# Move the activation transposes of the retention, mLSTM and first MLP slices from TensorE to VectorE 32×32 block transposes with SBUF-to-SBUF DMAs

A Trainium2 kernel in Tile, reviewed for correctness before it was run.

## The reference

~~~python
import math
import jax
import jax.numpy as jnp
from jax import lax
import numpy as np
D_MODEL = 2048
BATCH = 1
SEQ = 256
DEPTH = 2
CHUNK = 128
EPS = 1e-6
D_FF = 4 * D_MODEL
N_RET_LAYERS = (DEPTH + 1) // 2
N_MLSTM_LAYERS = DEPTH // 2
RET_HEADS = D_MODEL // 256
RET_DK = D_MODEL // RET_HEADS
RET_QK = RET_HEADS * RET_DK
RET_V = 2 * D_MODEL
RET_DV = RET_V // RET_HEADS
RET_IN = 2 * RET_QK + 2 * RET_V
ROPE_BASE = 10000.0
ML_HEADS = 8
ML_QK = D_MODEL // 2
ML_DQK = ML_QK // ML_HEADS
ML_V = D_MODEL
ML_DV = ML_V // ML_HEADS
ML_IN = 2 * ML_QK + 2 * ML_V + 2 * ML_HEADS
GATE_SOFTCAP = 15.0
kernel_name = "hybrid_retention_mlstm_sqrelu_sandwich"
def rms_norm(x, g):
    xf = x.astype(jnp.float32)
    y = xf * lax.rsqrt(jnp.mean(xf * xf, axis=-1, keepdims=True) + EPS)
    return (y * g.astype(jnp.float32)).astype(x.dtype)
def rotary(t, cos, sin):
    t1, t2 = jnp.split(t, 2, axis=-1)
    return jnp.concatenate([t1 * cos - t2 * sin, t2 * cos + t1 * sin], axis=-1)
def to_chunks(t):
    b, s, h, d = t.shape
    return t.reshape(b, s // CHUNK, CHUNK, h, d).transpose(1, 0, 3, 2, 4)
def gate_chunks(t):
    b, s, h = t.shape
    return t.reshape(b, s // CHUNK, CHUNK, h).transpose(1, 0, 3, 2)
def from_chunks(t):
    nc, b, h, c, d = t.shape
    return t.transpose(1, 0, 3, 2, 4).reshape(b, nc * c, h, d)
def retention(h, w_in, w_out, cos, sin):
    b, s, _ = h.shape
    proj = h @ w_in
    q, k, v, g = jnp.split(proj, [RET_QK, 2 * RET_QK, 2 * RET_QK + RET_V], axis=-1)
    q = rotary(q.reshape(b, s, RET_HEADS, RET_DK).astype(jnp.float32), cos, sin)
    k = rotary(k.reshape(b, s, RET_HEADS, RET_DK).astype(jnp.float32), cos, sin) * (RET_DK ** -0.5)
    v = v.reshape(b, s, RET_HEADS, RET_DV).astype(jnp.float32)
    log_gamma = jnp.log1p(-jnp.power(2.0, -5.0 - jnp.arange(RET_HEADS, dtype=jnp.float32)))
    idx = jnp.arange(CHUNK, dtype=jnp.float32)
    rel = idx[:, None] - idx[None, :]
    decay = jnp.where(rel >= 0, jnp.exp(jnp.maximum(rel, 0.0) * log_gamma[:, None, None]), 0.0)
    xi = jnp.exp((idx + 1.0) * log_gamma[:, None])[..., None]
    zeta = jnp.exp((CHUNK - 1.0 - idx) * log_gamma[:, None])[..., None]
    g_chunk = jnp.exp(CHUNK * log_gamma)[:, None, None]
    def step(state, xs):
        qc, kc, vc = xs
        scores = jnp.einsum('bhnd,bhmd->bhnm', qc, kc) * decay
        inner = jnp.einsum('bhnm,bhme->bhne', scores, vc)
        cross = jnp.einsum('bhnd,bhde->bhne', qc, state) * xi
        new_state = state * g_chunk + jnp.einsum('bhmd,bhme->bhde', kc * zeta, vc)
        return new_state, inner + cross
    state0 = jnp.zeros((b, RET_HEADS, RET_DK, RET_DV), jnp.float32)
    _, y = lax.scan(step, state0, (to_chunks(q), to_chunks(k), to_chunks(v)))
    y = from_chunks(y)
    mu = jnp.mean(y, axis=-1, keepdims=True)
    var = jnp.mean(jnp.square(y - mu), axis=-1, keepdims=True)
    y = ((y - mu) * lax.rsqrt(var + EPS)).reshape(b, s, RET_V).astype(h.dtype)
    return (jax.nn.silu(g) * y) @ w_out
def mlstm(h, w_in, b_gate, norm_g, w_out):
    b, s, _ = h.shape
    proj = h @ w_in
    q, k, v, o, gates = jnp.split(
        proj, [ML_QK, 2 * ML_QK, 2 * ML_QK + ML_V, 2 * ML_QK + 2 * ML_V], axis=-1)
    gates = gates.astype(jnp.float32) + b_gate.astype(jnp.float32)
    gates = GATE_SOFTCAP * jnp.tanh(gates / GATE_SOFTCAP)
    i_log = gates[..., :ML_HEADS]
    f_log = jax.nn.log_sigmoid(gates[..., ML_HEADS:])
    q = q.reshape(b, s, ML_HEADS, ML_DQK).astype(jnp.float32)
    k = k.reshape(b, s, ML_HEADS, ML_DQK).astype(jnp.float32) * (ML_DQK ** -0.5)
    v = v.reshape(b, s, ML_HEADS, ML_DV).astype(jnp.float32)
    causal = jnp.tril(jnp.ones((CHUNK, CHUNK), dtype=bool))
    def step(carry, xs):
        c_st, n_st, m_st = carry
        qc, kc, vc, ic, fc = xs
        bcum = jnp.cumsum(fc, axis=-1)
        d_log = bcum[..., :, None] - bcum[..., None, :] + ic[..., None, :]
        d_log = jnp.where(causal, d_log, -jnp.inf)
        inter_log = bcum + m_st[..., None]
        m_out = jnp.maximum(inter_log, jnp.max(d_log, axis=-1))
        d_w = jnp.exp(d_log - m_out[..., None])
        inter_w = jnp.exp(inter_log - m_out)
        scores = jnp.einsum('bhnd,bhsd->bhns', qc, kc) * d_w
        num = jnp.einsum('bhns,bhse->bhne', scores, vc) \
            + inter_w[..., None] * jnp.einsum('bhnd,bhde->bhne', qc, c_st)
        den = jnp.sum(scores, axis=-1) + inter_w * jnp.einsum('bhnd,bhd->bhn', qc, n_st)
        h_out = num / jnp.maximum(jnp.abs(den), jnp.exp(-m_out))[..., None]
        b_tot = bcum[..., -1]
        w_log = b_tot[..., None] - bcum + ic
        m_new = jnp.maximum(b_tot + m_st, jnp.max(w_log, axis=-1))
        w_s = jnp.exp(w_log - m_new[..., None])
        carry_decay = jnp.exp(b_tot + m_st - m_new)
        kw = kc * w_s[..., None]
        c_new = carry_decay[..., None, None] * c_st + jnp.einsum('bhsd,bhse->bhde', kw, vc)
        n_new = carry_decay[..., None] * n_st + jnp.sum(kw, axis=2)
        return (c_new, n_new, m_new), h_out
    carry0 = (jnp.zeros((b, ML_HEADS, ML_DQK, ML_DV), jnp.float32),
              jnp.zeros((b, ML_HEADS, ML_DQK), jnp.float32),
              jnp.zeros((b, ML_HEADS), jnp.float32))
    _, y = lax.scan(step, carry0, (to_chunks(q), to_chunks(k), to_chunks(v),
                                   gate_chunks(i_log), gate_chunks(f_log)))
    y = from_chunks(y)
    y = y * lax.rsqrt(jnp.mean(y * y, axis=-1, keepdims=True) + EPS)
    y = (y.reshape(b, s, ML_V) * norm_g.astype(jnp.float32)).astype(h.dtype)
    return (y * jax.nn.sigmoid(o)) @ w_out
def sqrelu_mlp(h, w1, w2):
    return jnp.square(jax.nn.relu(h @ w1)) @ w2
def setup_inputs(seed: int = 0) -> dict:
    key = jax.random.key(seed)
    ks = jax.random.split(key, 12)
    f32 = jnp.float32
    x = jax.random.normal(ks[0], (BATCH, SEQ, D_MODEL), f32)
    positions = jnp.broadcast_to(jnp.arange(SEQ, dtype=jnp.int32), (BATCH, SEQ))
    norm_g = 1.0 + 0.05 * jax.random.normal(ks[1], (DEPTH, 4, D_MODEL), f32)
    ret_w_in = jax.random.normal(ks[2], (N_RET_LAYERS, D_MODEL, RET_IN), f32) * D_MODEL ** -0.5
    ret_w_out = jax.random.normal(ks[3], (N_RET_LAYERS, RET_V, D_MODEL), f32) * RET_V ** -0.5
    mlstm_w_in = jax.random.normal(ks[4], (N_MLSTM_LAYERS, D_MODEL, ML_IN), f32) * D_MODEL ** -0.5
    i_bias = 0.1 * jax.random.normal(ks[5], (N_MLSTM_LAYERS, ML_HEADS), f32)
    f_bias = jnp.linspace(3.0, 6.0, ML_HEADS, dtype=f32)[None, :] \
        + 0.1 * jax.random.normal(ks[6], (N_MLSTM_LAYERS, ML_HEADS), f32)
    mlstm_b_gate = jnp.concatenate([i_bias, f_bias], axis=-1)
    mlstm_norm_g = 1.0 + 0.05 * jax.random.normal(ks[7], (N_MLSTM_LAYERS, ML_V), f32)
    mlstm_w_out = jax.random.normal(ks[8], (N_MLSTM_LAYERS, ML_V, D_MODEL), f32) * ML_V ** -0.5
    mlp_w1 = jax.random.normal(ks[9], (DEPTH, D_MODEL, D_FF), f32) * D_MODEL ** -0.5
    mlp_w2 = jax.random.normal(ks[10], (DEPTH, D_FF, D_MODEL), f32) * D_FF ** -0.5
    return {"x": x, "positions": positions, "norm_g": norm_g,
            "ret_w_in": ret_w_in, "ret_w_out": ret_w_out,
            "mlstm_w_in": mlstm_w_in, "mlstm_b_gate": mlstm_b_gate,
            "mlstm_norm_g": mlstm_norm_g, "mlstm_w_out": mlstm_w_out,
            "mlp_w1": mlp_w1, "mlp_w2": mlp_w2}
def reference(x, positions, norm_g, ret_w_in, ret_w_out, mlstm_w_in, mlstm_b_gate,
              mlstm_norm_g, mlstm_w_out, mlp_w1, mlp_w2):
    inv_freq = jnp.power(ROPE_BASE, -jnp.linspace(0.0, 1.0, RET_DK // 2, dtype=jnp.float32))
    ang = positions.astype(jnp.float32)[..., None, None] * inv_freq
    cos, sin = jnp.cos(ang), jnp.sin(ang)
    for i in range(DEPTH):
        g = norm_g[i]
        h = rms_norm(x, g[0])
        if i % 2 == 0:
            j = i // 2
            y = retention(h, ret_w_in[j], ret_w_out[j], cos, sin)
        else:
            j = i // 2
            y = mlstm(h, mlstm_w_in[j], mlstm_b_gate[j], mlstm_norm_g[j], mlstm_w_out[j])
        x = x + rms_norm(y, g[1])
        y = sqrelu_mlp(rms_norm(x, g[2]), mlp_w1[i], mlp_w2[i])
        x = x + rms_norm(y, g[3])
    return x
_drawn_inputs = setup_inputs
def setup_inputs(seed=0):
    import zlib
    import numpy as np
    out = dict(_drawn_inputs(seed))
    spreads = {}
    factors = {}
    for name, (base, spread) in spreads.items():
        noise = np.random.default_rng([zlib.crc32(name.encode()), seed]).standard_normal(out[name].shape)
        drawn = base * np.exp(spread * noise) if base else spread * noise
        out[name] = jnp.asarray(drawn.astype(out[name].dtype))
    for name, factor in factors.items():
        out[name] = (out[name] * factor).astype(out[name].dtype)
    return out
~~~

## The kernel before

This version passed the check below.

Parts that the change does not touch are left out, as marked.

~~~python
from contextlib import ExitStack
import numpy as np
import concourse.bass as bass
import concourse.tile as tile
from concourse import mybir
from concourse.masks import make_identity
from concourse._compat import with_exitstack
F32 = mybir.dt.float32
F32R = mybir.dt.float32r
BF16 = mybir.dt.bfloat16
I32 = mybir.dt.int32
AF = mybir.ActivationFunctionType
ALU = mybir.AluOpType
AX = mybir.AxisListType
PSUM = bass.MemoryType.PSUM
P = 128
D = 2048
KT = D // P
S = 256
EPS = 1e-6
MAGIC = 12582912.0
TWO_PI = float(np.float32(2.0 * np.pi))
HALF = float(np.float32(0.49999997))
KA = 2
KB = 2 * KA
UN = 4 // KA
CE = KA * 512
KG = 4 * KA
SPLIT = 9
RAW = 4
# ... lines 31 to 34 left out
NV = 11
NG = 3
PACE = 1.5
X0 = 9
XN = 1
WARM = 14
EARLY = 4
RH, RV = 8, 4096
MV, MG = 2048, 6144
# ... lines 44 to 52 left out
def trunk(ctx, tc, x, xt, positions, gcols, grows, w_rqk, w_rvg, w_ro, w_mqk, w_mvo, w_mg, b_gate,
          mg_cols, w_mo, w1a, w1b, w2, inv_freq, decay, out):
    nc = tc.nc
    const = ctx.enter_context(tc.tile_pool(name="const", bufs=1))
    wp = ctx.enter_context(tc.tile_pool(name="wp", bufs=SPLIT))
    work = ctx.enter_context(tc.tile_pool(name="work", bufs=1))
    small = ctx.enter_context(tc.tile_pool(name="small", bufs=3))
    dram = ctx.enter_context(tc.tile_pool(name="dram", bufs=1, space=bass.MemoryType.DRAM))
    psA = ctx.enter_context(tc.tile_pool(name="psA", bufs=4, space=PSUM))
    psB = ctx.enter_context(tc.tile_pool(name="psB", bufs=4, space=PSUM))
    gc_0 = const.tile([P, KT], F32, name="gc_0")
    nc.scalar.dma_start(out=gc_0, in_=gcols[:, 0:KT])
    gc_sb = const.tile([P, 2, 4, KT], F32, name="gc_sb")
    nc.gpsimd.dma_start(out=gc_sb.rearrange("p a b k -> p (a b k)"), in_=gcols)
    ident = const.tile([P, P], F32, name="ident")
    make_identity(nc, ident)
    neg_half = const.tile([P, 4], F32, name="neg_half")
    nc.gpsimd.memset(neg_half, -0.5)
    ones = const.tile([P, 2, 2, 2], F32, name="ones")
    nc.gpsimd.memset(ones, 1.0)
    x_sb = const.tile([P, 2, D], F32, name="x_sb")
    yacc = const.tile([P, 2, D], F32, name="yacc")
    hT_room = const.tile([P, 128 + KT * 2 * S], F32R, name="hT")
    hT = hT_room[:, 72:72 + KT * 2 * S].rearrange("p (k s) -> p k s", s=2 * S)
    rs = const.tile([P, 2, 2], F32, name="rs")
    rrow = const.tile([P, S], F32, name="rrow")
    xt_sb = [work.tile([P, KT // 2, S], F32, tag="zT", name="xt_sb", bufs=2) for _ in range(2)]
# ... lines 80 to 84 left out
    mg_sb = const.tile([P, KT], F32, name="mg_sb")
    nc.gpsimd.dma_start(out=mg_sb, in_=mg_cols)
    bg_sb = const.tile([8, 2], F32, name="bg_sb")
# ... lines 88 to 97 left out
    due = []
    def later(delay, fn):
        due.append((now[0] + delay, fn))
    def load_w(w):
        return lambda raw, queue: queue.dma_start(out=raw, in_=w)
    def mm_a(ps, xt, kt0, t, w, first, last, cols=slice(0, 512)):
        wh = w[0].rearrange("p (t c) -> p t c", c=512)
        wl = w[1].rearrange("p (t c) -> p t c", c=512)
        for i in range(KA):
# ... lines 107 to 110 left out
            nc.tensor.matmul(ps, xl, wh[:, i, cols], start=False, stop=last and i == KA - 1)
    def upper_b(ps, xt, kt0, wh, first, last):
        wh = wh.rearrange("p (t c) -> p t c", c=256)
        for i in range(KB):
            for j in range(2):
                nc.tensor.matmul(ps[j], wh[:, i, j * P:(j + 1) * P], xt[:, kt0 + i, :],
                                 start=first and i == 0, stop=last and i == KB - 1)
    def lower_b(ps, xt, kt0, wl):
        wl = wl.rearrange("p (t c) -> p t c", c=256)
        for i in range(KB):
            for j in range(2):
                nc.tensor.matmul(ps[j][:, 0:S], wl[:, i, j * P:(j + 1) * P], xt[:, kt0 + i, 0:S],
                                 start=False, stop=False)
    def halves(dst, ps):
        nc.scalar.copy(dst, ps[:, S:2 * S])
        nc.vector.tensor_tensor(dst, ps[:, 0:S], dst, op=ALU.add)
    def acc_tile():
        return psA.tile([P, 512], F32, tag="acc", name="acc")
    def block_a(w, evac, skew=False, before=None, tile=acc_tile):
        n = KT // KA
        ids = [chunk(load_w(w[c])) for c in range(n)]
        box = {}
        def part(t, c, ws):
            if c == 0:
                box[t] = tile()
# ... lines 136 to 186 left out
    def block_b(w, evac, between={}):
# ... lines 188 to 191 left out
        for k, turn in enumerate(turns):
# ... lines 193 to 205 left out
            if k in between:
                step(lambda ws, f=between[k]: f())
    def out_slice(w, zt, first, between={}):
        for nb in range(4):
            box = {}
# ... lines 211 to 229 left out
    def out_last(w, zt, layer, which, gcol, final):
        ids = [[chunk(load_w(w[nb, c])) for c in range(UN)] for nb in range(4)]
        state = {"ps": {}, "ss": {}}
        def finish(t, i, lo, hi):
            last = hi == D
            if last:
                pre = small.tile([P, 1], F32, tag="v", name="pre")
# ... lines 237 to 245 left out
            else:
                square_sum(y, ss)
                m = small.tile([P, 1], F32, tag="m", name="m")
                nc.vector.scalar_tensor_tensor(m, ss, 1.0 / D, pre, op0=ALU.mult, op1=ALU.add)
                r = small.tile([P, 1], F32, tag="r", name="r")
# ... lines 251 to 253 left out
        def piece(ts, i, lo, hi):
            nb, cols = lo // 512, slice(lo % 512, (hi - 1) % 512 + 1)
            for c in range(UN):
                def go(ws, c=c):
                    z = zt()
                    if lo == 0 and c == 0:
                        if 0 in ts:
                            load_rows(state, layer, which)
                        for t in ts:
                            state["ss"][t] = small.tile([P, 5], F32, tag="ss", name="ss")
# ... lines 264 to 278 left out
    def load_rows(state, layer, which):
        rows = []
        for i, tag in enumerate(("vh", "vb")):
            r = work.tile([P, 1032 if tag == "vh" else 1024], F32, tag=tag, name="rows")
# ... lines 283 to 286 left out
        state["rows"] = rows
    def split_scaled(src, r, h, l):
        nc.scalar.mul(h, src, r)
        nc.vector.scalar_tensor_tensor(l, src, r, h.bitcast(F32), op0=ALU.mult, op1=ALU.subtract)
    def weigh(ps, w, j):
        pt = work.tile([P, 384], F32, tag="rs", name="pt")
        nc.vector.tensor_tensor(pt, ps, w, op=ALU.mult)
        h = work.tile([P, 384], F32R, tag="s%d" % j, name="pth")
        l = work.tile([P, 384], F32R, tag="s%d" % (2 + j), name="ptl")
        nc.scalar.copy(h, pt)
        nc.vector.tensor_tensor(l, pt, h.bitcast(F32), op=ALU.subtract)
        return h, l
    def mm_pv(ps, pt, sl, vh, vl, first, last):
        nc.tensor.matmul(ps, pt[0][:, sl], vh, start=first, stop=False)
        nc.tensor.matmul(ps, pt[0][:, sl], vl, start=False, stop=False)
        nc.tensor.matmul(ps, pt[1][:, sl], vh, start=False, stop=last)
    def warm_up():
        a = small.tile([P, 1], F32, tag="v", name="warm")
        nc.vector.memset(a, 0.0)
        nc.scalar.mul(a, a, 1.0)
        b = work.tile([P, 512], BF16, tag="rc", name="idle")
        nc.vector.memset(b, 0.0)
        ps = psA.tile([P, 512], F32, tag="acc", name="idle_ps")
        for _ in range(WARM):
            nc.tensor.matmul(ps, b[:, 0:P], b, start=True, stop=True)
    def square_sum(src, acc):
        junk = work.tile([P, 512], BF16, tag="rc", name="junk")
        nc.scalar.activation(junk[:, 0:src.shape[-1]], src, AF.Square, accum_out=acc)
    def rstd_many(ss, n, k):
        m = small.tile([P, k], F32, tag="mm", name="mm")
        nc.vector.tensor_scalar(m, ss, 1.0 / n, EPS, op0=ALU.mult, op1=ALU.add)
        r = small.tile([P, k], F32, tag="rm", name="rm")
        nc.gpsimd.tensor_tensor(r, m, neg_half[:, 0:k], op=ALU.pow)
        return r
    def rstd_of(ss, n, parts=4, out=None):
        v = small.tile([P, 1], F32, tag="v", name="v")
        if parts > 1:
            nc.vector.tensor_reduce(v, ss, axis=AX.X, op=ALU.add)
            ss = v
        m = small.tile([P, 1], F32, tag="m", name="m")
        nc.vector.tensor_scalar(m, ss, 1.0 / n, EPS, op0=ALU.mult, op1=ALU.add)
        if out is None:
            out = small.tile([P, 1], F32, tag="r", name="r")
        nc.gpsimd.tensor_tensor(out, m, neg_half[:, 0:1], op=ALU.pow)
        return out
    def residual(t, r, gcol, final):
        def add(nb):
            sl = slice(nb * 512, (nb + 1) * 512)
            if final and t and nb == 0:
                nc.scalar.mul(yacc[:, t, sl], yacc[:, t, sl], r)
                nc.gpsimd.tensor_tensor(x_sb[:, t, sl], yacc[:, t, sl], x_sb[:, t, sl], op=ALU.add)
            else:
                nc.vector.scalar_tensor_tensor(x_sb[:, t, sl], yacc[:, t, sl], r, x_sb[:, t, sl],
                                               op0=ALU.mult, op1=ALU.add)
        for nb in range(4):
            if final:
                add(nb)
            else:
                later(nb + t, lambda nb=nb: add(nb))
        if final:
            for i, nb in enumerate((1, 2, 3, 0)):
                sl = slice(nb * 512, (nb + 1) * 512)
                (nc.scalar if i % 2 else nc.sync).dma_start(out=out[t * P:(t + 1) * P, sl], in_=x_sb[:, t, sl])
        if not final:
            pre_norm(t, gcol, D1 if t else D0)
            if t == 0:
                held.update(range(now[0], now[0] + 5))
                slow.update(range(now[0] + 5, now[0] + 15))
    def pre_norm(t, gcol, delays):
        for nb in range(4):
            later(delays[nb], lambda nb=nb: turn_x(t, nb, gcol))
        later(delays[4], lambda: norm(t))
    def turn_x(t, nb, gcol):
        transpose_split(x_sb[:, t, nb * 512:(nb + 1) * 512], hT, 4 * nb, t, gcol)
    def norm(t):
        ss = small.tile([P, 4], F32, tag="ss2", name="ss2")
        for nb in range(4):
            later(nb, lambda nb=nb: square_sum(x_sb[:, t, nb * 512:(nb + 1) * 512], ss[:, nb:nb + 1]))
        def finish():
            rstd_of(ss, D, out=rs[:, t, 0:1])
            nc.gpsimd.tensor_scalar(rs[:, t, 1:2], rs[:, t, 0:1], 0.5, None, op0=ALU.mult)
        later(5, finish)
    def row_scale():
        ps = psB.tile([P, S], F32, tag="b", name="rr")
        for t in range(2):
            nc.tensor.matmul(ps[:, t * P:(t + 1) * P], rs[:, t, 0:1].broadcast_to([P, P]), ident,
                             start=True, stop=True)
        nc.scalar.copy(rrow, ps)
    def transpose_split(src, dst, kt0, t, gcol=None):
        ps = psB.tile([P, 4, P], F32, tag="b", name="tr")
        for i in range(4):
            nc.tensor.transpose(ps[:, i, :], src[:, i * P:(i + 1) * P], ident)
        hs = slice(t * P, (t + 1) * P)
        ls = slice(S + t * P, S + (t + 1) * P)
        if gcol is None:
            h = dst[:, kt0:kt0 + 4, hs]
            nc.scalar.copy(h, ps)
            nc.vector.tensor_tensor(dst[:, kt0:kt0 + 4, ls], ps, h.bitcast(F32), op=ALU.subtract)
        else:
            for i in range(4):
                nc.scalar.mul(dst[:, kt0 + i, hs], ps[:, i, :], gcol[:, kt0 + i:kt0 + i + 1])
            for i in range(4):
                h = dst[:, kt0 + i, hs]
                g = gcol[:, kt0 + i:kt0 + i + 1]
                nc.vector.scalar_tensor_tensor(dst[:, kt0 + i, ls], ps[:, i, :], g, h.bitcast(F32),
                                               op0=ALU.mult, op1=ALU.subtract)
    def z_tile():
        return work.tile([P, 4, 2 * S], F32R, tag="zT", name="zT", bufs=2)
    cos = const.tile([P, S], F32, name="cos")
    sin = const.tile([P, S], F32, name="sin")
    inv = small.tile([P, 1], F32, tag="inv", name="inv", bufs=1)
    nc.gpsimd.dma_start(out=inv, in_=inv_freq)
    pos_i = work.tile([P, S], I32, tag="z", name="pos_i", bufs=2)
    nc.gpsimd.dma_start(out=pos_i, in_=positions.partition_broadcast(P))
    def make_rotary():
        def tmp(nm):
            tag = {"ang": "s0", "al": "s2", "acc": "s3", "rnd": "q", "frac": "rs"}[nm]
            return work.tile([P, S], F32, tag=tag, name=nm)
        ang = tmp("ang")
        nc.vector.tensor_copy(ang, pos_i)
        nc.vector.tensor_scalar(ang, ang, inv, None, op0=ALU.mult)
        ahr = work.tile([P, S], F32R, tag="s1", name="ahr")
        nc.vector.tensor_copy(ahr, ang)
        ah = ahr.bitcast(F32)
        al = tmp("al")
        nc.vector.tensor_tensor(al, ang, ah, op=ALU.subtract)
        p = inv_two_pi_parts(5)
        acc = tmp("acc")
        rnd = tmp("rnd")
        nc.vector.tensor_scalar(acc, ah, p[4], None, op0=ALU.mult)
        for src, c in ((al, p[3]), (ah, p[3]), (al, p[2])):
            nc.vector.scalar_tensor_tensor(acc, src, c, acc, op0=ALU.mult, op1=ALU.add)
        frac = tmp("frac")
        def fold(src, c):
            nc.vector.tensor_scalar(rnd, src, c, MAGIC, op0=ALU.mult, op1=ALU.add)
            nc.vector.tensor_scalar(rnd, rnd, MAGIC, None, op0=ALU.subtract)
            nc.vector.scalar_tensor_tensor(frac, src, c, rnd, op0=ALU.mult, op1=ALU.subtract)
            nc.vector.tensor_tensor(acc, acc, frac, op=ALU.add)
        def angle(dst, shift):
            if shift:
                nc.vector.tensor_scalar(acc, acc, shift, None, op0=ALU.add)
            nc.vector.tensor_scalar(rnd, acc, MAGIC, None, op0=ALU.add)
            nc.vector.tensor_scalar(rnd, rnd, MAGIC, None, op0=ALU.subtract)
            nc.vector.tensor_tensor(frac, acc, rnd, op=ALU.subtract)
            nc.vector.tensor_scalar(frac, frac, HALF, -HALF, op0=ALU.min, op1=ALU.max)
            nc.scalar.activation(dst, frac, AF.Sin, scale=TWO_PI)
        for n, (src, c) in enumerate(((ah, p[2]), (al, p[1]), (ah, p[1]), (al, p[0]), (ah, p[0]))):
            later(2 + n, lambda src=src, c=c: fold(src, c))
        later(8, lambda: angle(sin, 0.0))
        later(9, lambda: angle(cos, 0.25))
        later(10, scale_rotary)
    def scale_rotary():
        row_scale()
        nc.vector.tensor_tensor(cos, cos, rrow, op=ALU.mult)
        nc.vector.tensor_tensor(sin, sin, rrow, op=ALU.mult)
    def spread(scores, values, turn, first, last):
        def go():
            values()
            later(4, lambda: turn(0))
            later(5 if last else 6, lambda: turn(1))
        return {0: scores, 2: go} if last else {2: scores, 5: go} if first else {1: scores, 3: go}
    def retention_phase(layer):
        live = [dict() for _ in range(RH)]
        def v_evac(h):
            def go(ps, t):
                if t == 0:
                    live[h]["vh"] = work.tile([P, 1032], F32R, tag="vh", name="vh")
                    live[h]["vl"] = work.tile([P, 1032], F32R, tag="vl", name="vl")
                sl = slice(t * 512, (t + 1) * 512)
                split_scaled(ps, rs[:, t, 0:1], live[h]["vh"][:, sl], live[h]["vl"][:, sl])
            return go
        def g_evac(h):
            def go(ps, t):
                if t == 0:
                    live[h]["g"] = work.tile([P, 1024], F32, tag="vb", name="g")
                nc.scalar.activation(live[h]["g"][:, t * 512:(t + 1) * 512], ps, AF.Silu,
                                     scale=rs[:, t, 0:1])
            return go
        def qk_evac(h, nm, scale):
            def go(ps):
                a = work.tile([P, 2, S], F32, tag="rc", name="rc")
                b = work.tile([P, 2, S], F32, tag="rs", name="rs")
                r = work.tile([P, 2, S], F32, tag=nm, name=nm)
                for j in range(2):
                    halves(r[:, j], ps[j])
                    for dst, f in ((a, cos), (b, sin)):
                        if scale == 1.0:
                            nc.vector.tensor_tensor(dst[:, j], r[:, j], f, op=ALU.mult)
                        else:
                            nc.vector.scalar_tensor_tensor(dst[:, j], r[:, j], scale, f,
                                                           op0=ALU.mult, op1=ALU.mult)
                nc.gpsimd.tensor_tensor(r[:, 0, :], a[:, 0, :], b[:, 1, :], op=ALU.subtract)
                nc.gpsimd.tensor_tensor(r[:, 1, :], a[:, 1, :], b[:, 0, :], op=ALU.add)
                live[h][nm] = r
                if nm == "q":
                    dc = work.tile([P, 384], F32, tag="w", name="dc", bufs=2)
                    nc.gpsimd.dma_start(out=dc, in_=decay[h])
                    live[h]["dc"] = dc
            return go
        def attn(h, last=False):
            L = live[h]
            def scores():
                ps = psB.tile([P, 384], F32, tag="b", name="sc")
# ... lines 490 to 494 left out
            def values():
                mv = small.tile([P, 2, 2], F32, tag="mv", name="mv")
                pv = []
                for t in range(2):
                    ps = psB.tile([P, 512], F32, tag="b", name="pv")
                    pairs = ((0, 0),) if t == 0 else ((128, 0), (256, 1))
                    for i, (c, m) in enumerate(pairs):
                        sl = slice(m * 512, (m + 1) * 512)
                        mm_pv(ps, L["pt"], slice(c, c + P), L["vh"][:, sl], L["vl"][:, sl],
                              i == 0, i == len(pairs) - 1)
                    pv.append(ps)
                for t in range(2):
                    st = small.tile([P, 6], F32, tag="st", name="st")
                    nc.vector.bn_stats(st, pv[t])
                    nc.vector.bn_aggr(mv[:, t, :], st)
                r = rstd_many(mv[:, :, 1], 1.0, 2)
                def scale():
                    L["z"] = []
                    for t in range(2):
                        z = work.tile([P, 512], F32, tag="z", name="z", bufs=2)
                        nc.vector.tensor_scalar(z, pv[t], mv[:, t, 0:1], r[:, t:t + 1],
                                                op0=ALU.subtract, op1=ALU.mult)
                        nc.vector.tensor_tensor(z, z, L["g"][:, t * 512:(t + 1) * 512], op=ALU.mult)
                        L["z"].append(z)
                later(1, scale)
            def turn(t):
                if t == 0:
                    L["zT"] = z_tile()
                transpose_split(L["z"][t], L["zT"], 0, t)
            return spread(scores, values, turn, h == 0, last)
        def in_v(h):
            block_a(w_rvg[h], v_evac(h))
        def in_g(h):
            block_a(w_rvg[RH + h], g_evac(h))
        def in_qk(h, between={}):
            block_b(w_rqk[h], qk_evac(h, "q", 1.0), between)
            block_b(w_rqk[RH + h], qk_evac(h, "k", 0.0625), {k - 4: f for k, f in between.items()})
        v_evac0, g_evac0 = v_evac(0), g_evac(0)
        def start(c):
            for low in range(2):
                for kt in (2 * c, 2 * c + 1):
                    src = xt_sb[kt // 8][:, kt % 8, :]
                    g = gc_0[:, kt:kt + 1]
                    if low:
                        nc.vector.scalar_tensor_tensor(hT[:, kt, S:2 * S], src, g, hT[:, kt, 0:S].bitcast(F32),
                                                       op0=ALU.mult, op1=ALU.subtract)
                    elif c < EARLY:
                        nc.vector.tensor_scalar(hT[:, kt, 0:S], src, g, None, op0=ALU.mult)
                    else:
                        nc.scalar.mul(hT[:, kt, 0:S], src, g)
            if c == 0:
                later(N0, lambda: norm(0))
                later(N1, lambda: norm(1))
        block_a(w_rvg[0], lambda ps, t: later(NV, lambda: v_evac0(ps, t)), before=start,
                tile=lambda: psB.tile([P, 512], F32, tag="b", name="acc0"))
        step(lambda ws: make_rotary())
        block_a(w_rvg[RH], lambda ps, t: later(NG, lambda: g_evac0(ps, t)))
        in_qk(0)
        for h in range(1, RH):
# ... lines 554 to 556 left out
            if h < RH - 1:
                out_slice(w_ro[h - 1], lambda h=h: live[h - 1]["zT"], h == 1)
        out_slice(w_ro[RH - 2], lambda: live[RH - 2]["zT"], False, attn(RH - 1, True))
        out_last(w_ro[RH - 1], lambda: live[RH - 1]["zT"], layer, 1,
                 gc_sb[:, layer, 2, :], False)
    def mlstm_phase(layer):
        G = 4
        live = [dict() for _ in range(G)]
        gt = {}
        def gates():
            n = KT // KG
            box = []
            for c in range(n):
                def go(ws, c=c):
                    if c == 0:
                        box.append(acc_tile())
                    wh = ws[0][0].rearrange("p (t c) -> p t c", c=P)
                    for i in range(KG):
# ... lines 575 to 583 left out
        def gate_math(ps):
            tags = {"e": "s0", "u": "s1", "d": "s2", "ln": "s3", "ig": "rc", "fg": "rs", "M": "s1",
                    "bc": "s2", "a": "s0", "mo": "s3", "ab": "rs"}
            def t8(nm):
                return work.tile([P, S], F32, tag=tags[nm], name=nm)[0:8]
            one8 = work.tile([P, P], F32, tag="z", name="one8", bufs=2)[0:8]
            nc.gpsimd.memset(one8, 1.0)
            b15 = small.tile([8, 2], F32, tag="b15", name="b15", bufs=1)
            nc.vector.tensor_scalar(b15, bg_sb, 1.0 / 15.0, None, op0=ALU.mult)
            ig, fg = t8("ig"), t8("fg")
            raw = work.tile([P, S], F32, tag="s0", name="graw")
            low = work.tile([P, S], F32, tag="s1", name="glow")
            halves(raw, ps)
            nc.scalar.copy(low[0:40], raw[64:104])
            nc.vector.tensor_tensor(raw[0:40], raw[0:40], low[0:40], op=ALU.add)
            nc.vector.tensor_tensor(raw[0:40], raw[0:40], rrow[0:40], op=ALU.mult)
            nc.scalar.activation(ig, raw[0:8, :], AF.Tanh, bias=b15[:, 0:1], scale=1.0 / 15.0)
            nc.scalar.activation(fg, raw[32:40, :], AF.Tanh, bias=b15[:, 1:2], scale=1.0 / 15.0)
            nc.vector.tensor_scalar(ig, ig, 15.0, None, op0=ALU.mult)
            nc.vector.tensor_scalar(fg, fg, 15.0, None, op0=ALU.mult)
            e, u, d = t8("e"), t8("u"), t8("d")
            nc.vector.scalar_tensor_tensor(d, fg, -1.0, fg, op0=ALU.mult, op1=ALU.max)
            nc.scalar.activation(e, d, AF.Exp, scale=-1.0)
            nc.vector.tensor_scalar(u, e, 1.0, None, op0=ALU.add)
            ln = t8("ln")
            nc.scalar.activation(ln, u, AF.Ln)
            nc.vector.tensor_scalar(d, u, 1.0, None, op0=ALU.subtract)
            nc.vector.tensor_tensor(e, e, d, op=ALU.subtract)
            nc.vector.reciprocal(u, u)
            nc.vector.tensor_tensor(e, e, u, op=ALU.mult)
# ... lines 614 to 623 left out
            mn = small.tile([8, 1], F32, tag="mn", name="mn", bufs=1)
# ... lines 625 to 628 left out
            Md = dram.tile([8, S], F32, name="Md")
            nc.gpsimd.dma_start(out=Md, in_=M)
            gt.update(a=a, ab=ab, Md=Md, mo=mo)
        def gate_cols():
            ps = psB.tile([P, 5, 8], F32, tag="b", name="gc")
# ... lines 634 to 636 left out
            ac = const.tile([P, 3, 8], F32, name="ac")
            en = const.tile([P, 2, 8], F32, name="en")
# ... lines 639 to 642 left out
        def v_evac(g):
            def go(ps, t):
                if t == 0:
                    for nm, one in (("vh", 1.0), ("vl", 0.0)):
                        v = work.tile([P, 1032], F32R, tag=nm, name=nm)
                        live[g][nm] = v.rearrange("p (t h c) -> p t h c", t=2, h=2)
                        nc.gpsimd.tensor_scalar(live[g][nm][:, :, :, 256:258], ones, one, None,
                                                op0=ALU.mult)
                split_scaled(ps.rearrange("p (h c) -> p h c", h=2), rs[:, t, 0:1],
                             live[g]["vh"][:, t, :, 0:256], live[g]["vl"][:, t, :, 0:256])
            return go
        def o_evac(g):
            def go(ps, t):
                if t == 0:
                    live[g]["o"] = work.tile([P, 1024], F32, tag="vb", name="o")
                o = live[g]["o"][:, t * 512:(t + 1) * 512]
                nc.scalar.activation(o, ps, AF.Tanh, scale=rs[:, t, 1:2])
                nc.gpsimd.tensor_scalar(o, o, 0.5, 0.5, op0=ALU.mult, op1=ALU.add)
            return go
        def qk_evac(g, nm, scale):
            def go(ps):
                r = work.tile([P, 2, S], F32, tag=nm, name=nm)
                for j in range(2):
                    halves(r[:, j], ps[j])
                    if scale is None:
                        nc.vector.tensor_tensor(r[:, j], r[:, j], rrow, op=ALU.mult)
                    else:
                        nc.vector.scalar_tensor_tensor(r[:, j], r[:, j], scale, rrow,
                                                       op0=ALU.mult, op1=ALU.mult)
                live[g][nm] = r
            return go
        def attn(g):
            L = live[g]
            def load_m():
                L["w"] = []
                for j in range(2):
                    h = 2 * g + j
                    w = work.tile([P, 384], F32, tag="w", name="w", bufs=2)
                    m = gt["Md"][h:h + 1, :]
                    nc.gpsimd.dma_start(out=w[:, 0:S], in_=m.partition_broadcast(P))
                    nc.gpsimd.dma_start(out=w[:, S:384], in_=m[:, P:S].partition_broadcast(P))
                    L["w"].append(w)
            def weights():
                for j in range(2):
# ... lines 687 to 695 left out
            def scores():
                weights()
                L["pt"] = []
                for j in range(2):
                    ps = psB.tile([P, 384], F32, tag="b", name="sc")
                    for m, n0, n1, c0 in ((0, 0, 256, 0), (1, 128, 256, 256)):
                        nc.tensor.matmul(ps[:, c0:c0 + n1 - n0], L["k"][:, j, m * P:(m + 1) * P],
                                         L["q"][:, j, n0:n1], start=True, stop=True)
                    L["pt"].append(weigh(ps, L["w"][j], j))
            def values():
                pv = []
                for t in range(2):
                    for j in range(2):
                        ps = psB.tile([P, 512], F32, tag="b", name="pv")
                        pairs = ((0, 0),) if t == 0 else ((128, 0), (256, 1))
                        for i, (c, m) in enumerate(pairs):
                            mm_pv(ps[:, 0:258], L["pt"][j], slice(c, c + P), L["vh"][:, m, j, :],
                                  L["vl"][:, m, j, :], i == 0, i == len(pairs) - 1)
                        pv.append(ps)
                d = small.tile([P, 4], F32, tag="d", name="d")
                for i, ps in enumerate(pv):
                    t, h = i // 2, 2 * g + i % 2
                    di = d[:, i:i + 1]
                    nc.vector.tensor_scalar(di, ps[:, 256:257], -1.0, gt["en"][:, t, h:h + 1],
                                            op0=ALU.mult, op1=ALU.max)
                    nc.vector.tensor_tensor(di, ps[:, 256:257], di, op=ALU.max)
                nc.vector.reciprocal(d, d)
                ss = small.tile([P, 4], F32, tag="ssh", name="ssh")
                for i, ps in enumerate(pv):
                    junk = work.tile([P, 512], BF16, tag="rc", name="junk")
                    nc.scalar.activation(junk[:, 0:256], ps[:, 0:256], AF.Square, scale=d[:, i:i + 1],
                                         accum_out=ss[:, i:i + 1])
                def scale():
                    r = rstd_many(ss, 256.0, 4)
                    nc.gpsimd.tensor_tensor(r, r, d, op=ALU.mult)
                    def finish():
                        L["z"] = []
                        for t in range(2):
                            z = work.tile([P, 512], F32, tag="z", name="z", bufs=2)
                            for j in range(2):
                                i = 2 * t + j
                                o = L["o"][:, t * 512 + j * 256:t * 512 + (j + 1) * 256]
                                nc.vector.scalar_tensor_tensor(z[:, j * 256:(j + 1) * 256],
                                                               pv[i][:, 0:256], r[:, i:i + 1], o,
                                                               op0=ALU.mult, op1=ALU.mult)
                            L["z"].append(z)
                    later(1, finish)
                later(1, scale)
            def turn(t):
                if t == 0:
                    L["zT"] = z_tile()
                transpose_split(L["z"][t], L["zT"], 0, t, mg_sb[:, 4 * g:4 * g + 4])
            def values_next():
                values()
                if g + 1 < G:
                    live[g + 1]["load_m"]()
            L["load_m"] = load_m
            return spread(scores, values_next, turn, g == 0, g == G - 1)
        def in_v(g, skew=False):
            block_a(w_mvo[g], v_evac(g), skew)
        def in_o(g):
            block_a(w_mvo[4 + g], o_evac(g))
        def in_qk(g, between={}):
            block_b(w_mqk[g], qk_evac(g, "q", None), between)
            block_b(w_mqk[4 + g], qk_evac(g, "k", float(np.float32(128.0 ** -0.5))),
                    {k - 4: f for k, f in between.items()})
        parts = [attn(g) for g in range(G)]
        in_v(0, skew=True)
        gates()
        in_o(0)
        step(lambda ws: gate_cols())
        in_qk(0)
        for g in range(1, G):
            in_qk(g, parts[g - 1])
            in_v(g)
            in_o(g)
            if g < G - 1:
                out_slice(w_mo[g - 1], lambda g=g: live[g - 1]["zT"], g == 1)
        out_slice(w_mo[G - 2], lambda: live[G - 2]["zT"], False, parts[G - 1])
        out_last(w_mo[G - 1], lambda: live[G - 1]["zT"], layer, 1,
                 gc_sb[:, layer, 2, :], False)
    def mlp_phase(layer, final):
        NS = 16
        a, b = w1b[layer], w2[layer]
        mids = [None] * NS
        first = {}
        def evac_rows(ps, t):
            r = work.tile([P, 512], F32, tag="z", name="r", bufs=2)
            nc.scalar.activation(r, ps, AF.Relu, scale=rs[:, t, 0:1])
            nc.vector.tensor_tensor(r, r, r, op=ALU.mult)
            first[t] = r
        def turn():
            mids[0] = z_tile()
            for t in range(2):
                transpose_split(first[t], mids[0], 0, t)
        def evac_cols(s, half):
            def go(ps):
                if half == 0:
                    mids[s] = z_tile()
                r = work.tile([P, 2, S], F32, tag="rc", name="r")
                for j in range(2):
                    halves(r[:, j], ps[j])
                    nc.vector.scalar_tensor_tensor(r[:, j], r[:, j], 0.0, rrow, op0=ALU.max, op1=ALU.mult)
                r2 = work.tile([P, 2, S], F32, tag="rs", name="r2")
                nc.gpsimd.tensor_tensor(r2, r, r, op=ALU.mult)
                h = mids[s][:, 2 * half:2 * half + 2, 0:S]
                nc.scalar.square(h, r)
                nc.vector.tensor_tensor(mids[s][:, 2 * half:2 * half + 2, S:2 * S], r2, h.bitcast(F32),
                                        op=ALU.subtract)
            return go
        def in_slice(s, between={}):
            for half in range(2):
                block_b(a[2 * (s - 1) + half], evac_cols(s, half),
# ... lines 809 to 811 left out
        for s in range(2, NS):
            out_slice(b[s - 2], lambda s=s: mids[s - 2], s == 2)
            in_slice(s)
        out_slice(b[NS - 2], lambda: mids[NS - 2], False)
        nxt = None if final else gc_sb[:, layer + 1, 0, :]
        out_last(b[NS - 1], lambda: mids[NS - 1], layer, 3, nxt, final)
    retention_phase(0)
    mlp_phase(0, False)
    mlstm_phase(1)
    mlp_phase(1, True)
    def pace(n):
        return n // 2 + (n > 0) if n < 16 else int(8 + (n - 15) * PACE)
    last_use = {}
    for n, (ids, _) in enumerate(steps):
# ... lines 826 to 830 left out
    def load_to(end, queue=nc.sync):
        for i in range(loaded[0], min(end, len(loads))):
            before = {1: (2, 4), 2: (4, 6), 3: (6, 8), 4: (8, 12), 6: (12, 16)}
            if i in before and i < 4:
                load_xt(*before[i], nc.sync if i == 1 else queue)
            for k in range(XN * (i - X0), XN * (i - X0 + 1)):
                if 0 <= k < 8:
                    load_x(k // 4, k % 4)
            tiles[i] = wp.tile([P, CE], F32, tag="raw", name="raw", bufs=RAW)
            if i == 0:
                nc.sync.dma_start(out=tiles[i][:, 0:512], in_=w_rvg[0, 0, :, 0:512])
                load_xt(0, 2, nc.scalar)
                nc.sync.dma_start(out=tiles[i][:, 512:CE], in_=w_rvg[0, 0, :, 512:CE])
            else:
                loads[i](tiles[i], queue)
# ... lines 846 to 852 left out
    for n, (ids, fn) in enumerate(steps):
# ... lines 854 to 858 left out
        def split_next(now):
# ... lines 860 to 863 left out
            wh = wp.tile([P, CE], F32R, tag="wh", name="wh")
            for part in (slice(0, 512), slice(512, CE)) if split < EARLY else (slice(0, CE),):
                nc.scalar.copy(wh[:, part], raw[:, part])
                if split == 0:
                    load_to(loaded[0] + 1, nc.scalar)
            packed = split in packed_ids
            wl = wh if packed else wp.tile([P, CE], F32R, tag="wl", name="wl")
            tiles[split] = (wh, wl)
            def low_packed():
                h, r = (t.rearrange("p (t c) -> p t c", c=P) for t in (wh, raw))
                nc.vector.tensor_tensor(h[:, :, 64:104], r[:, :, 0:40], h[:, :, 0:40].bitcast(F32),
                                        op=ALU.subtract)
            def low(early=split < EARLY):
                h = wh.bitcast(F32)
                for part in (slice(0, 512), slice(512, CE)) if early else (slice(0, CE),):
                    nc.vector.tensor_tensor(wl[:, part], raw[:, part], h[:, part], op=ALU.subtract)
            if packed:
# ... lines 881 to 923 left out
def kernel(**inputs):
# ... lines 925 to 952 left out
    args = [nc.dram_tensor(k, v.shape, mybir.dt.from_np(v.dtype), kind="ExternalInput").ap()
            for k, v in arrays.items()]
    out = nc.dram_tensor("out", (S, D), F32, kind="ExternalOutput").ap()
# ... lines 956 to 960 left out
~~~

## The change

The change takes most of the 128×128 activation transposes of the retention, mLSTM and first MLP slices off TensorE and out of PSUM. A new helper, `turn_blocks`, transposes 32×32 blocks on VectorE, moves the blocks to their final partitions with four DMAs on the sync queue, and then makes the high and low F32R parts from SBUF. Retention and mLSTM gate their outputs in place in the `g` and `o` tiles, and the MLP's first rows move to the `q` and `k` slots. This leaves the two `z` slots to the helper's staging tiles. The last head and the last group keep the TensorE path, where latency matters most.

~~~diff
--- before.py
+++ after.py
@@ -389,8 +389,35 @@
                 h = dst[:, kt0 + i, hs]
                 g = gcol[:, kt0 + i:kt0 + i + 1]
                 nc.vector.scalar_tensor_tensor(dst[:, kt0 + i, ls], ps[:, i, :], g, h.bitcast(F32),
                                                op0=ALU.mult, op1=ALU.subtract)
+    def turn_blocks(src, dst, kt0, t, gcol=None):
+        b = work.tile([P, 512], F32, tag="z", name="zb", bufs=2)
+        nc.vector.transpose(b.rearrange("p (m k c) -> p k m c", m=4, c=32),
+                            src.rearrange("p (k m c) -> p k m c", m=4, c=32))
+        def place():
+            q = work.tile([P, 512], F32, tag="z", name="zq", bufs=2)
+            for i in range(4):
+                cols = slice(P * i, P * i + P)
+                nc.sync.dma_start(out=q[:, cols].rearrange("(m a) f -> a m f", a=32),
+                                  in_=b[32 * i:32 * i + 32].rearrange("a (m f) -> a m f", m=4))
+            later(2, lambda: parts(q.rearrange("p (i k c) -> p k i c", k=4, c=32)))
+        def parts(q):
+            def part(k, lo):
+                return dst[:, k, lo + t * P:lo + t * P + P].rearrange("p (i c) -> p i c", c=32)
+            for i in range(4):
+                if gcol is None:
+                    nc.scalar.copy(part(kt0 + i, 0), q[:, i])
+                else:
+                    nc.scalar.mul(part(kt0 + i, 0), q[:, i], gcol[:, i:i + 1])
+            for i in range(4):
+                h = part(kt0 + i, 0).bitcast(F32)
+                if gcol is None:
+                    nc.vector.tensor_tensor(part(kt0 + i, S), q[:, i], h, op=ALU.subtract)
+                else:
+                    nc.vector.scalar_tensor_tensor(part(kt0 + i, S), q[:, i], gcol[:, i:i + 1], h,
+                                                   op0=ALU.mult, op1=ALU.subtract)
+        later(1, place)
     def z_tile():
         return work.tile([P, 4, 2 * S], F32R, tag="zT", name="zT", bufs=2)
     cos = const.tile([P, S], F32, name="cos")
     sin = const.tile([P, S], F32, name="sin")
@@ -513,15 +540,16 @@
                     for t in range(2):
                         z = work.tile([P, 512], F32, tag="z", name="z", bufs=2)
                         nc.vector.tensor_scalar(z, pv[t], mv[:, t, 0:1], r[:, t:t + 1],
                                                 op0=ALU.subtract, op1=ALU.mult)
-                        nc.vector.tensor_tensor(z, z, L["g"][:, t * 512:(t + 1) * 512], op=ALU.mult)
-                        L["z"].append(z)
+                        g = L["g"][:, t * 512:(t + 1) * 512]
+                        nc.vector.tensor_tensor(g, z, g, op=ALU.mult)
+                        L["z"].append(g)
                 later(1, scale)
             def turn(t):
                 if t == 0:
                     L["zT"] = z_tile()
-                transpose_split(L["z"][t], L["zT"], 0, t)
+                (transpose_split if last else turn_blocks)(L["z"][t], L["zT"], 0, t)
             return spread(scores, values, turn, h == 0, last)
         def in_v(h):
             block_a(w_rvg[h], v_evac(h))
         def in_g(h):
@@ -730,22 +758,21 @@
                     nc.gpsimd.tensor_tensor(r, r, d, op=ALU.mult)
                     def finish():
                         L["z"] = []
                         for t in range(2):
-                            z = work.tile([P, 512], F32, tag="z", name="z", bufs=2)
                             for j in range(2):
                                 i = 2 * t + j
                                 o = L["o"][:, t * 512 + j * 256:t * 512 + (j + 1) * 256]
-                                nc.vector.scalar_tensor_tensor(z[:, j * 256:(j + 1) * 256],
-                                                               pv[i][:, 0:256], r[:, i:i + 1], o,
+                                nc.vector.scalar_tensor_tensor(o, pv[i][:, 0:256], r[:, i:i + 1], o,
                                                                op0=ALU.mult, op1=ALU.mult)
-                            L["z"].append(z)
+                            L["z"].append(L["o"][:, t * 512:(t + 1) * 512])
                     later(1, finish)
                 later(1, scale)
             def turn(t):
                 if t == 0:
                     L["zT"] = z_tile()
-                transpose_split(L["z"][t], L["zT"], 0, t, mg_sb[:, 4 * g:4 * g + 4])
+                (transpose_split if g == G - 1 else turn_blocks)(L["z"][t], L["zT"], 0, t,
+                                                                 mg_sb[:, 4 * g:4 * g + 4])
             def values_next():
                 values()
                 if g + 1 < G:
                     live[g + 1]["load_m"]()
@@ -779,16 +806,16 @@
         a, b = w1b[layer], w2[layer]
         mids = [None] * NS
         first = {}
         def evac_rows(ps, t):
-            r = work.tile([P, 512], F32, tag="z", name="r", bufs=2)
+            r = work.tile([P, 512], F32, tag="qk"[t], name="r")
             nc.scalar.activation(r, ps, AF.Relu, scale=rs[:, t, 0:1])
             nc.vector.tensor_tensor(r, r, r, op=ALU.mult)
             first[t] = r
         def turn():
             mids[0] = z_tile()
             for t in range(2):
-                transpose_split(first[t], mids[0], 0, t)
+                turn_blocks(first[t], mids[0], 0, t)
         def evac_cols(s, half):
             def go(ps):
                 if half == 0:
                     mids[s] = z_tile()
~~~

## The check

The check is the build for the chip, then a run in the instruction-level simulator with its race detector on. The run must end, and the outputs must be finite and agree with the reference within bounds. The ways it can end:

A. it passes
B. a data race: two accesses to the same memory (SBUF, PSUM or DRAM) that nothing orders, a PSUM bank conflict among them
C. a semaphore race: a wait that different increments can meet, or an increment or clear that is not ordered with a wait and can change what the wait sees
D. deadlock or hang: instructions wait on each other for ever, whether the build finds the cycle, the simulator stops, or the run times out
E. NaN or inf turns up in an output or on the way
F. wrong values: finite, but they differ from the reference by more than the check allows
G. a read of memory that was never written or still holds another tile's data, or an access out of bounds
H. the build refuses the kernel: no space, an operand or instruction that the hardware rules do not allow, or a check of the builder such as low-precision accumulation
I. the chip stops the program with an error

## The review, before the run

**Slots of tag `z` (highest risk).** `turn_blocks` takes two tiles of this tag per call: `b` ("zb"), written at once by `nc.vector.transpose`, and `q` ("zq"), first written in `place`, one step later. Both say `bufs=2`, so the tag has two slots in all. `b` is released only when its four DMA readers are done, and those same DMAs are the writers of `q`. One call therefore needs both slots at the same time.

Retention and mLSTM, non-last heads: `spread` gives `later(4, turn(0))` and `later(6, turn(1))`. Counting from `go`:
- +4: b0 takes slot 0.
- +5: q0 takes slot 1, and b0 is free after its DMAs.
- +6: b1 takes slot 0.
- +7: `parts(q0)` reads slot 1, and q1 then takes it.
- +9: `parts(q1)`.

The temporaries in retention's `scale` are dead after `tensor_tensor(g, z, g)`. The two-step spacing makes this path work with two slots.

The MLP has no such spacing. `turn()` runs `for t in range(2): turn_blocks(first[t], mids[0], 0, t)` within one step. Each call writes its `b` immediately and only queues `place` with `later(1, place)`. The order of first writes is therefore b0, b1, q0, q1.
- b0 and b1 fill both slots.
- q0's first write is a DMA that reads b0, and it needs a slot.
- b0 can be released only after q0's DMAs.
- b1 can be released only after q1's DMAs, and q1 comes behind q0 in the tag's order.

Nothing can move. The tiles of a tag are first written in code order, so the scheduler cannot put q0 ahead of b1. Moving `evac_rows` to `tag="qk"[t]` removed its own two tiles from `z`, but four staging tiles still meet two slots. This happens in `mlp_phase(0, False)` and again in the final MLP, and it is a slot cycle that the build finds.

**Partition stepping in the DMA.** `q[:, cols].rearrange("(m a) f -> a m f", a=32)` is an SBUF destination whose second dimension steps 32 partitions. The Trainium skill's DMA page ("DMA: Bandwidth & Descriptors") says such a pattern builds but takes its partition from dim 0 only, so the data lands elsewhere in the row. If the simulator follows that rule, partitions 32–127 of `q` are not written by these DMAs. The `parts` reads would then be refused or give wrong values. A stricter builder could refuse the pattern while tracing, before scheduling. Sources `b[32*i:32*i+32]` are plain.

**Index map, read flat.** The transpose gives `b[32a+r, 128m+32k+c] = src[32a+c, 128k+32m+r]`. The DMAs give `q[32m+r, 128i+f] = b[32i+r, 128m+f]`. `q` viewed as `p k i c` then gives feature `128k+32m+r` and token `32i+c`, which matches `dst[:, k, t*P + token]`. This is correct under flat addressing.

**VectorE transpose operands.** Both are fp32, [128, 4, 4, 32], with a contiguous run of 32 and three free dimensions. This is plausible, though the builder's shape rule is not visible here.

**In-place gating.** `g` and `o` are written exactly over one of their own inputs, element for element. The `vb` slot is held until `turn(1)`. The next writer of `vb` comes after the following `in_v`, or in `load_rows`, and Tile orders it. Safe.

**`q`/`k` for the MLP rows.** Both are [P, 512] F32, the same size as the users before them, whose scores are finished. Safe.

**gcol.** mLSTM passes a four-column slice and `gcol[:, i:i+1]` matches it. Every other caller uses `kt0 = 0`. Safe.

**Numerics.** The high part is rounded to F32R on write, and the low part is `q` minus that high part. This is the same split as before.

**PSUM and semaphores.** The helper uses no PSUM, and Tile emits every wait.

The place that deserves the least trust is the MLP `turn()` with both `turn_blocks` calls in one step.

Chances: A 6%, B 2%, C 1%, D 71%, E 1%, F 4%, G 5%, H 9%, I 1%.

Forecast: D.

## The result

The version deadlocked.

~~~text
DeadlockException: Deadlock detected!
Tile zq_6695 (needed by I-6696, InstDMACopy from kernel.py::401) is waiting for a slot of tag 'z' of pool 'work' (bufs=2); all of that tag's slots are held by zb_6669, zb_6671.
If the tiles on a line above must be live at the same time, raise bufs= for their tag or give some of them another tag.
  line 983, in kernel: with tile.TileContext(nc) as tc:
~~~

## The repair

A later version passed the same check. Against the failing version:

~~~diff
--- before.py
+++ after.py
@@ -388,41 +388,43 @@
             for i in range(4):
                 h = dst[:, kt0 + i, hs]
                 g = gcol[:, kt0 + i:kt0 + i + 1]
                 nc.vector.scalar_tensor_tensor(dst[:, kt0 + i, ls], ps[:, i, :], g, h.bitcast(F32),
                                                op0=ALU.mult, op1=ALU.subtract)
     def turn_blocks(src, dst, kt0, t, gcol=None):
         b = work.tile([P, 512], F32, tag="z", name="zb", bufs=2)
         nc.vector.transpose(b.rearrange("p (m k c) -> p k m c", m=4, c=32),
                             src.rearrange("p (k m c) -> p k m c", m=4, c=32))
-        def place():
+        def away():
+            d = dram.tile([P, 512], F32, tag="zd", name="zd", bufs=2)
+            nc.sync.dma_start(out=d, in_=b)
+            later(2, lambda: back(d.rearrange("(i a) (m f) -> m a i f", i=4, m=4)))
+        def back(d):
             q = work.tile([P, 512], F32, tag="z", name="zq", bufs=2)
-            for i in range(4):
-                cols = slice(P * i, P * i + P)
-                nc.sync.dma_start(out=q[:, cols].rearrange("(m a) f -> a m f", a=32),
-                                  in_=b[32 * i:32 * i + 32].rearrange("a (m f) -> a m f", m=4))
+            for m in range(4):
+                nc.sync.dma_start(out=q[32 * m:32 * m + 32].rearrange("a (i f) -> a i f", i=4), in_=d[m])
             later(2, lambda: parts(q.rearrange("p (i k c) -> p k i c", k=4, c=32)))
         def parts(q):
             def part(k, lo):
                 return dst[:, k, lo + t * P:lo + t * P + P].rearrange("p (i c) -> p i c", c=32)
             for i in range(4):
                 if gcol is None:
                     nc.scalar.copy(part(kt0 + i, 0), q[:, i])
                 else:
                     nc.scalar.mul(part(kt0 + i, 0), q[:, i], gcol[:, i:i + 1])
             for i in range(4):
                 h = part(kt0 + i, 0).bitcast(F32)
                 if gcol is None:
                     nc.vector.tensor_tensor(part(kt0 + i, S), q[:, i], h, op=ALU.subtract)
                 else:
                     nc.vector.scalar_tensor_tensor(part(kt0 + i, S), q[:, i], gcol[:, i:i + 1], h,
                                                    op0=ALU.mult, op1=ALU.subtract)
-        later(1, place)
+        later(1, away)
     def z_tile():
         return work.tile([P, 4, 2 * S], F32R, tag="zT", name="zT", bufs=2)
     cos = const.tile([P, S], F32, name="cos")
     sin = const.tile([P, S], F32, name="sin")
     inv = small.tile([P, 1], F32, tag="inv", name="inv", bufs=1)
     nc.gpsimd.dma_start(out=inv, in_=inv_freq)
     pos_i = work.tile([P, S], I32, tag="z", name="pos_i", bufs=2)
     nc.gpsimd.dma_start(out=pos_i, in_=positions.partition_broadcast(P))
     def make_rotary():
@@ -464,19 +466,19 @@
         later(10, scale_rotary)
     def scale_rotary():
         row_scale()
         nc.vector.tensor_tensor(cos, cos, rrow, op=ALU.mult)
         nc.vector.tensor_tensor(sin, sin, rrow, op=ALU.mult)
     def spread(scores, values, turn, first, last):
         def go():
             values()
             later(4, lambda: turn(0))
-            later(5 if last else 6, lambda: turn(1))
+            later(5 if last else 8, lambda: turn(1))
         return {0: scores, 2: go} if last else {2: scores, 5: go} if first else {1: scores, 3: go}
     def retention_phase(layer):
         live = [dict() for _ in range(RH)]
         def v_evac(h):
             def go(ps, t):
                 if t == 0:
                     live[h]["vh"] = work.tile([P, 1032], F32R, tag="vh", name="vh")
                     live[h]["vl"] = work.tile([P, 1032], F32R, tag="vl", name="vl")
                 sl = slice(t * 512, (t + 1) * 512)
@@ -801,26 +803,26 @@
         out_slice(w_mo[G - 2], lambda: live[G - 2]["zT"], False, parts[G - 1])
         out_last(w_mo[G - 1], lambda: live[G - 1]["zT"], layer, 1,
                  gc_sb[:, layer, 2, :], False)
     def mlp_phase(layer, final):
         NS = 16
         a, b = w1b[layer], w2[layer]
         mids = [None] * NS
         first = {}
         def evac_rows(ps, t):
-            r = work.tile([P, 512], F32, tag="qk"[t], name="r")
+            r = work.tile([P, 512], F32, tag="z", name="r", bufs=2)
             nc.scalar.activation(r, ps, AF.Relu, scale=rs[:, t, 0:1])
             nc.vector.tensor_tensor(r, r, r, op=ALU.mult)
             first[t] = r
         def turn():
             mids[0] = z_tile()
             for t in range(2):
-                turn_blocks(first[t], mids[0], 0, t)
+                transpose_split(first[t], mids[0], 0, t)
         def evac_cols(s, half):
             def go(ps):
                 if half == 0:
                     mids[s] = z_tile()
                 r = work.tile([P, 2, S], F32, tag="rc", name="r")
                 for j in range(2):
                     halves(r[:, j], ps[j])
                     nc.vector.scalar_tensor_tensor(r[:, j], r[:, j], 0.0, rrow, op0=ALU.max, op1=ALU.mult)
                 r2 = work.tile([P, 2, S], F32, tag="rs", name="r2")
~~~

## Which parts matter

Each of these was run through the same check:

- only the part of the repair at lines 473 to 473 (from `later(5 if last else 6, lambda: turn(1))`) of the failing version: deadlocked, as before
- only the part of the repair at lines 810 to 810 (from `r = work.tile([P, 512], F32, tag="qk"[t], name="r")`) of the failing version: deadlocked ("DeadlockException: Deadlock detected! / Tile zb_6669 (needed by I-6670, InstStreamTranspose from kernel.py::395) is waiting for a slot of tag 'z' of pool 'work' (bufs=2); all of that tag's slots are held by r_6430, r_6559. / Tile raw_6679 (needed by I-6680, InstDMACopy from kernel.py::102) is waiting for a slot of tag 'raw' (without tag= or offset=, a tile's tag is its name) of pool 'wp' (bufs=4); all of that tag's slots are held by raw_6578, raw_6604, raw_6662, raw_6673.")
- only the part of the repair at lines 817 to 817 (from `turn_blocks(first[t], mids[0], 0, t)`) of the failing version: was refused by the build ("ValueError: I-1127: the build refuses the DMA traced at kernel.py:401. Dim 1 of its destination access pattern on zq_1126, [[512, 32], [16384, 4], [1, 128]] ([step, count] in elements), steps 32 partitions, but only dim 0's step may select partitions of SB. Step partitions in dim 0 only: reorder the other side of the copy instead, or issue one DMA for each step of dim 1. /   line 985, in kernel: r = _run(nc, [arrays], core_ids=[0])")
- the repair without its part at lines 473 to 473 (from `later(5 if last else 6, lambda: turn(1))`) of the failing version: passed the check
- the repair without its part at lines 810 to 810 (from `r = work.tile([P, 512], F32, tag="qk"[t], name="r")`) of the failing version: passed the check
- the repair without its part at lines 817 to 817 (from `turn_blocks(first[t], mids[0], 0, t)`) of the failing version: deadlocked ("DeadlockException: Deadlock detected! / Tile zb_6697 (needed by I-6698, InstStreamTranspose from kernel.py::395) is waiting for a slot of tag 'z' of pool 'work' (bufs=2); all of that tag's slots are held by r_6458, r_6587. / Tile raw_6707 (needed by I-6708, InstDMACopy from kernel.py::102) is waiting for a slot of tag 'raw' (without tag= or offset=, a tile's tag is its name) of pool 'wp' (bufs=4); all of that tag's slots are held by raw_6606, raw_6632, raw_6690, raw_6701.")

## Why

**Cause.** `turn_blocks` takes two tiles of tag `z` per call, with `bufs=2`. The first, `zb`, is written at once by `nc.vector.transpose`. The second, `zq`, is written one step later by the four DMAs in `place`, which read `zb`. The MLP's `turn()` makes two such calls in one step: `turn_blocks(first[t], mids[0], 0, t)` inside `for t in range(2)`.

**Order of events.** The first writes to the tag, in code order, are:

1. `zb` of t=0, at the transpose;
2. `zb` of t=1, at the next transpose;
3. `zq` of t=0, in the first deferred `place`;
4. `zq` of t=1, in the second.

The first two fill both slots. The third needs a slot. The t=0 `zb` is free only when its four DMAs have run, and those DMAs are the ones that fill the waiting `zq`. The t=1 `zb` is free only after the DMAs into the fourth tile, which comes behind the third. This is the message: `zq_6695` waits, and `zb_6669` and `zb_6671` hold the slots.

**Site.** The holders' numbers are two apart, as two calls in direct succession would give. In the run with only line 810 repaired, `zb_6669` waits on two `r` tiles, which are the MLP's rows. With only line 817 repaired, scheduling succeeds. With only line 473 repaired, the deadlock stays, so the retention and mLSTM spacing is not the cause. Which of the two MLP phases is named was not counted.

**What the repair does.**

- **Line 817** returns the MLP rows to `transpose_split`, which stages in PSUM and takes no `z` slot. This removes the deadlock itself; it does not silence a check. It gives up the VectorE path for those rows.
- **The DRAM route** (`away` and `back`) is needed for a second fault that the deadlock hid. With only line 817 repaired, the build refuses the DMA at line 401. Its destination is `[[512, 32], [16384, 4], [1, 128]]`, and 16384 / 512 = 32 partitions stepped in dim 1. The new code issues one DMA per `m` into `q[32 * m:32 * m + 32]` and does the reordering on the DRAM side. It also frees `zb` after one copy to DRAM, without any `zq`.
- **Line 473** (6 to 8) is not needed: the repair without it passed.
- **Line 810** is not needed: the repair without it passed. It only puts the rows back on tag `z`, which is harmless once line 817 stops using that tag there. Alone, or with line 817 left out, it deadlocks in another way. Two `r` tiles hold both slots, and the `zb` that must read the first of them waits. The `raw` line in those messages looks like a consequence, but the omitted lines do not let that be traced.

**Not settled.** The DRAM route plus line 817, with neither 473 nor 810, was not run. The DRAM route with line 817 and line 810 both as in the failing version was not run either. There `zb` no longer depends on `zq`, so the cycle described above would be gone. The run without line 817 does not answer this, because it carried the `r` tiles on tag `z`.

## On a chip

The deadlock is found while the kernel is built, so no program from this version reaches a chip; this rests on the tool message. The hidden DMA fault would do harm if a builder let it through: the Trainium skill's page "DMA: Bandwidth & Descriptors" says an SBUF-side pattern that steps whole partitions in a later dim is mis-addressed and lands in unrelated bytes.

## The review in hindsight

The forecast was right, and the deciding step was writing out the order of first writes, "b0, b1, q0, q1", against two slots. It then noted that q0's own DMAs are what free b0. The tool names that waiter and those holders. The claim that the two-step spacing works in retention and mLSTM is borne out: with line 817 alone repaired, scheduling finished with the spacing still at 6.

The review also named the illegal partition step, citing the DMA rule, but left open whether it would be refused, misplaced or unwritten. It allowed that a builder "could refuse the pattern while tracing, before scheduling". In the runs the refusal comes after scheduling: the deadlock is raised from line 983 and the refusal from line 985. Under an explicit rule that only dim 0 selects partitions, that DMA deserved to be called a second certain fault and not a conditional one.

## What to carry to other kernels

When a helper takes two tiles of one tag and the second is filled from the first, count its slots at every call site, not only at the one with the widest spacing. Two calls issued together can fill all slots with first-stage tiles before any second-stage tile gets one. Moving a caller's source tile onto the same tag can make a further cycle of the same kind.

For DMAs into or out of SBUF, divide each later dim's step on the SBUF side by the row length: a non-zero whole number of rows is meant as a partition step, which belongs in dim 0 or in separate DMAs. Fixing the first reported fault may uncover the next one.
